# A change to a kernel

A Trainium2 kernel in raw Bass. Each change is traced through the code before it is run; then its result is given, and at the end why.

## The inputs

From the reference program:

~~~python
D_MODEL = 1024
BATCH = 1
SEQ = 256
DEPTH = 1
N_MEM = 256
MIX_WIDTH = D_MODEL
ML_HEADS = 4
ML_WIDTH = MIX_WIDTH // 2
ML_HEAD_DIM = ML_WIDTH // ML_HEADS
ML_CHUNK = 64
ML_CONV = 4
SWA_HEAD_DIM = 64
SWA_WIDTH = MIX_WIDTH - ML_WIDTH
SWA_HEADS = SWA_WIDTH // SWA_HEAD_DIM
SWA_KV_HEADS = SWA_HEADS // 4
SWA_GROUP = SWA_HEADS // SWA_KV_HEADS
SWA_KV_WIDTH = SWA_KV_HEADS * SWA_HEAD_DIM
WINDOW = 128
BLOCK = 128
REL_BUCKETS = 32
REL_MAX_DIST = 128
XA_HEADS = 4
XA_HEAD_DIM = D_MODEL // XA_HEADS
D_FF = 256 * ((8 * D_MODEL // 3 + 255) // 256)
FFN_CONV = 3
ALPHA = (2.0 * DEPTH) ** 0.25
BETA = (8.0 * DEPTH) ** -0.25
EPS = 1e-5
IN_SPLITS = (2 * ML_WIDTH, 3 * ML_WIDTH, 4 * ML_WIDTH, 4 * ML_WIDTH + ML_HEADS, 4 * ML_WIDTH + 2 * ML_HEADS, 4 * ML_WIDTH + 2 * ML_HEADS + SWA_WIDTH, 4 * ML_WIDTH + 2 * ML_HEADS + SWA_WIDTH + SWA_KV_WIDTH)
N_IN = IN_SPLITS[-1] + SWA_KV_WIDTH
f32 = jnp.float32
SC_WIDTH = D_MODEL // 4
SC_GROUPS = 4
SC_KERNEL = 3
def setup_inputs(seed=0):
    out = dict(first_inputs(seed))
    for name, value in second_inputs(seed + 1).items():
        if name != "x":
            out[name + "_2"] = value
    return out
def setup_inputs(seed=0):
    import zlib
    import numpy as np
    out = dict(_drawn_inputs(seed))
    spreads = {}
    factors = {'ml_conv_b': 8.0,
     'ml_i_bias': 42.468,
     'ml_norm_g': 4.99,
     'swa_sinks': 8.0,
     'ffn_conv_b': 5.156,
     'ssm_conv_b_2': 8.0,
     'ssm_d_2': 4.127,
     'ssm_norm_w_2': 5.217}
    for name, (base, spread) in spreads.items():
        noise = np.random.default_rng([zlib.crc32(name.encode()), seed]).standard_normal(out[name].shape)
        drawn = base * np.exp(spread * noise) if base else spread * noise
        out[name] = __import__('jax').numpy.asarray(drawn.astype(out[name].dtype))
    for name, factor in factors.items():
        out[name] = (out[name] * factor).astype(out[name].dtype)
    return out
~~~

## The kernel

This version passes the check below. Parts that the changes do not touch are left out, as marked.

~~~python
from contextlib import ExitStack
import numpy as np
import concourse.bass as bass
from concourse import mybir
F32 = mybir.dt.float32
F32R = mybir.dt.float32r
ALU = mybir.AluOpType
ACT = mybir.ActivationFunctionType
AX = mybir.AxisListType.X
T = 256
ALPHA = 2.0 ** 0.25
LN_EPS = 1e-5
RMS_EPS = 1e-6
BIG = 1e30
HALF = 4
NRAW = 6
NHL = 4
AHEAD = 3
VEC = {}
def _vec_layout():
    at = 0
# ... lines 22 to 31 left out
CON = {"ident": 0, "mneg": 128, "mstrict": 256, "tri": 384, "ones": 512, "o128": 640, "o256": 768,
       "o1024": 896}
NC_ = 897
class Queue:
    def __init__(self, sem):
        self.sem, self.n, self.todo, self.seen = sem, 0, [], {}
    def wait(self, *tokens):
        need = {}
        for t in tokens:
            if t is not None:
                k = id(t[0])
                if t[1] > self.seen.get(k, 0) and t[1] > need.get(k, (None, 0))[1]:
                    need[k] = t
        for k, (sem, v) in need.items():
            self.seen[k] = v
            self.todo.append(lambda e, s=sem, v=v: e.wait_ge(s, v))
    def do(self, fn, *tokens, inc=True):
        self.wait(*tokens)
        if not inc:
            self.todo.append(fn)
            return None
        self.n += 1
        self.todo.append(lambda e: fn(e).then_inc(self.sem, 1))
        return (self.sem, self.n)
    def now(self):
        return (self.sem, self.n)
class Bank:
    def __init__(self, ap):
        self.ap, self.free, self.held = ap, [], False
class Banks:
    def __init__(self, banks):
        self.banks, self.i = banks, 0
    def get(self):
        while True:
            b = self.banks[self.i % len(self.banks)]
            self.i += 1
            if not b.held:
                return b
def build(nc, A, out):
    with ExitStack() as ctx:
        def sb(name, cols, dt=F32):
            return ctx.enter_context(nc.sbuf_tensor(name, [128, cols], dt))
        def sem(name):
            return ctx.enter_context(nc.semaphore(name))
        PE, AC, DV, SP, GP = (Queue(sem(n)) for n in ("s_pe", "s_act", "s_dve", "s_sp", "s_pool"))
        con = sb("con", NC_)
        vec = sb("vec", NV)
        raw = sb("raw", NRAW * 1024)
# ... lines 80 to 87 stand in the diff
        st = sb("st", 4 * T)[:, :].rearrange("p (a t) -> p a t", t=T)
        FA_N = 60 * 256
        FA = sb("FA", FA_N)
        SMALL = sb("small", 448)
        CB = sb("cb", 1024)
        bk = [Bank(ctx.enter_context(nc.psum_tensor(f"ps{i}", [128, 512], F32))[:, :]) for i in range(8)]
        lin, att = Banks(bk[0:3]), Banks(bk[3:8])
        ROWS = [SQ[:, i // 2, (i % 2) * T:(i % 2 + 1) * T] for i in range(4)] + [st[:, i, :] for i in range(3)]
        at = [0]
        def fa(blocks):
            v = FA[:, at[0] * 256:(at[0] + blocks) * 256]
            at[0] += blocks
            assert at[0] * 256 <= FA_N, at[0]
            return v
        def fat(blocks):
            return fa(blocks).rearrange("p (k t) -> p k t", t=T)
        def C(name, n=128, p=128):
            return con[0:p, CON[name]:CON[name] + n]
        def V(name, i=0, n=1, p=128):
            return vec[0:p, VEC[name] + i:VEC[name] + i + n]
        def act(o, i, f, *w, **kw):
            return AC.do(lambda e: e.activation(o, i, f, **kw), *w)
        def tt(o, a, b, op, *w):
            return DV.do(lambda e: e.tensor_tensor(o, a, b, op), *w)
        def ts(o, a, s1, s2, op0, op1, *w):
            if op1 is None:
                return DV.do(lambda e: e.tensor_scalar(o, a, s1, None, op0), *w)
            return DV.do(lambda e: e.tensor_scalar(o, a, s1, s2, op0, op1), *w)
        def stt(o, a, s, b, op0, op1, *w):
            return DV.do(lambda e: e.scalar_tensor_tensor(out=o, in0=a, scalar=s, in1=b, op0=op0, op1=op1), *w)
        def copy(o, i, *w):
            return DV.do(lambda e: e.tensor_copy(o, i), *w)
        def recip(o, i, *w):
            return DV.do(lambda e: e.reciprocal(o, i), *w)
# ... lines 122 to 124 left out
        def mm(o, l, r, *w, start=True, stop=True, inc=False):
            return PE.do(lambda e: e.matmul(o, l, r, start=start, stop=stop, skip_group_check=True), *w, inc=inc)
# ... lines 127 to 129 left out
        def dma(o, i, *w, s=None, q=None):
# ... lines 131 to 134 left out
            q.wait(*w)
            q.todo.append(lambda e: e.dma_start(o, i).then_inc(s, 16))
# ... lines 137 to 150 left out
        def add(key, w, c0, kt, mod=0, spread=False):
            for k0 in range(0, kt, HALF):
                n = min(HALF, kt - k0)
                plan.append(((key, k0), plain(w, c0, k0, n), n, True))
                if spread and mod:
                    add_mod(1)
                    mod -= 1
            add_mod(mod)
        def add2(key, w, c0, key1, w1, c1, kt=8, mod=0):
# ... lines 160 to 163 left out
        def add_wide(key, w, c0, kt, mod=0):
            for k0 in range(0, kt, 2):
                part = (slice(0, 128), slice(0, 2), slice(0, 512),
                        w[k0 * 128:(k0 + 2) * 128, c0:c0 + 512].rearrange("(k p) c -> p k c", p=128))
                plan.append(((key, k0), [part], 2, "wide"))
            add_mod(mod)
        w_in, w_out, w2 = A["w_in"], A["w_out"], A["w_in_2"]
# ... lines 171 to 173 left out
        add(("o", 0), w_in, 1536, 8, mod=0)
        add(("skv", 0), w_in, 2568, 8, mod=0)
        for c in range(2):
            for k0 in (0, 4):
                parts = [(slice(0, 128), slice(0, 4), slice(128 * g, 128 * g + 128),
                          w_in[k0 * 128:(k0 + 4) * 128, 2056 + 256 * g + 128 * c:2056 + 256 * g + 128 * c + 128]
                          .rearrange("(k p) c -> p k c", p=128)) for g in range(2)]
                plan.append(((("sq", c), k0), parts, 4, "pairs"))
        add(("o", 1), w_in, 1792, 8, mod=0)
        for k0 in (0, 4):
# ... lines 184 to 192 stand in the diff
                      w_out[512 + 256 * g:768 + 256 * g, 256 * c:256 * c + 256]
                      .rearrange("(j p) c -> p j c", p=64)) for g in range(2)]
            plan.append(((("wout", c), 4), parts, 4, True))
            add_mod(int(c < 3))
        add2(("xq", 0), A["xa_wq"], 0, ("xq", 1), A["xa_wq"], 256, mod=1)
        for c in (2, 3):
            add(("xq", c), A["xa_wq"], 256 * c, 8, mod=1)
        for c in range(4):
            add(("xo", c), A["xa_wo"], 256 * c, 8)
        for c in range(11):
            if c == 0:
                add2(("up", 0), A["ffn_w_up"], 0, ("up", 11), A["ffn_w_up"], 2816)
                continue
# ... lines 206 to 218 stand in the diff
        for c in range(4, 10):
            add(("gl", c), w2, 2824 + 256 * c, 8, mod=int(c > 5))
        for c in range(4):
            add(("yb", c), A["w_sb_out"], 256 * c, 2)
            if c < 2:
                add(("gl", 10 + c), w2, 2824 + 256 * (10 + c), 8)
        for c in range(4):
            add(("yc", c), A["w_ssm_out"], 256 * c, 4)
        add2(("wo", 0), A["w_o"], 0, ("wo", 1), A["w_o"], 256)
        for c in (2, 3):
# ... lines 229 to 241 left out
        hfree = [[] for _ in range(NHL)]
# ... lines 243 to 251 left out
        def load():
# ... lines 253 to 258 left out
            for ps, ks, cs, src in plan[i][1] if plan[i][3] is not None else ():
                rval[s] += 16
                dma(rawv(s, plan[i][3])[ps, ks, cs], src, *rfree[s], s=rsem[s])
# ... lines 262 to 265 left out
        t_vec = dma(vec[:, :], A["vecs"])
        t_con = dma(con[:, :], A["consts"])
        t_cb = dma(CB[:, :], bass.AP(tensor=A["c"].tensor, offset=0, ap=[[0, 128], [1, 1024]]))
        MOD = SMALL[:, 168:424]
        GM = MOD[:, 72:104]
        def mod_step(g, w, t):
            col = MOD[:, g:g + 1]
# ... lines 273 to 326 left out
        def weights(key, k0):
            i = take(key, k0)
            h, a, b = where[i]
            kind = plan[i][3]
            return h, hlv(hir, h, kind), hlv(lor, h, kind), a, b
        class Inp:
            def __init__(self, hi, lo):
                self.hi, self.lo, self.tok, self.free = hi, lo, {}, []
            def put(self, k, n, src, *w):
                a = act(self.hi[:, k:k + n, :], src, ACT.Copy, *w, *self.free)
                b = tt(self.lo[:, k:k + n, :], src, self.hi[:, k:k + n, :].bitcast(F32), ALU.subtract,
                       a, *w, *self.free)
                for j in range(k, k + n):
                    self.tok[j] = (a, b)
                return b
        def three(o, lh, ll, rh, rl, start, stop, low=None):
            mm(o, lh, rh, start=start, stop=False)
            a, b = (ll, rh), (lh, rl)
            mm(o, *a, start=False, stop=False)
            PE.wait(low)
            return PE.do(lambda e: e.matmul(o, *b, start=False, stop=stop, skip_group_check=True), inc=stop)
        def run(g):
            while True:
                try:
                    next(g)
                except StopIteration as e:
                    return e.value
        def linears(keys, kt, x, outs=None):
            return run(linears_g(keys, kt, x, outs))
        def linears_g(keys, kt, x, outs=None):
            bs = [lin.get() for _ in keys]
# ... lines 358 to 360 left out
            first = [True] * len(keys)
            done = [None] * len(keys)
            for b in bs:
                PE.wait(*b.free)
            for k0 in range(0, kt, HALF):
                n = min(HALF, kt - k0)
                ws = [weights(key, k0) for key in keys]
                for k in range(n):
                    kk = k0 + k
                    last = kk == kt - 1
                    for c, (h, hi, lo, ta, tb) in enumerate(ws):
                        PE.wait(ta, tb, x.tok[kk][0])
                        if oo[c][0][1] == "t":
                            PE.wait(x.tok[kk][1])
# ... lines 375 to 384 left out
                        if k == n - 1:
                            if not last:
                                fn = PE.todo.pop()
# ... lines 388 to 393 left out
        def wide_g(key, kt, x):
            bs = [lin.get() for _ in range(2)]
            done = [None] * 2
            for k0 in range(0, kt, 2):
                h, hi, lo, ta, tb = weights(key, k0)
                for k in range(2):
                    kk = k0 + k
                    PE.wait(ta, tb, *x.tok[kk])
                    for m in range(2):
                        if kk == 0:
                            PE.wait(*bs[m].free)
                        tk = slice(m * 128, m * 128 + 128)
                        done[m] = three(bs[m].ap, x.hi[:, kk, tk], x.lo[:, kk, tk], hi[:, k, :], lo[:, k, :], kk == 0, kk == kt - 1)
                hfree[h] = [PE.do(PE.todo.pop()) if done[1] is None else done[1]]
# ... lines 408 to 413 stand in the diff
            r = yield from linears_g([key], kt, x, outs)
            return r[0]
        def wide2(ap):
            return ap.rearrange("p (b t) -> p b t", t=T)
        xin = Inp(INH, INL)
        for t, (k, n) in zip(t_xs, ((0, 2), (2, 2), (4, 4))):
            xin.put(k, n, X[:, k:k + n, :], t)
            if k == 0:
                stage()
        def split(name, *w):
            src, hi, lo = vec[:, VEC[name]:VEC[name] + 64], HIH[:, 20, 0:64], HIL[:, 20, 0:64]
# ... lines 425 to 442 left out
        base = at[0]
        QK = fat(8)
# ... lines 445 to 452 left out
        def bias_table():
# ... lines 454 to 460 left out
            sv = nc.dram_tensor("toeplitz", [16, 8, 384], F32).ap()
            t = dma(sv.rearrange("r h n -> (r h) n"), gv, t, q=GP)
            ts_ = []
            for i in range(8):
                src = bass.AP(tensor=sv.tensor, offset=127 - 16 * i, ap=[[8 * 384 - 1, 16], [384, 8], [1, 256]])
# ... lines 466 to 473 left out
        for c in range(4):
# ... lines 475 to 482 left out
            if c == 1:
                g = lin.get()
                PE.wait(*g.free, *tw)
# ... lines 486 to 510 left out
        got = {}
# ... lines 512 to 546 left out
        at[0] = tmp0
# ... lines 548 to 551 left out
        PE.wait(t9, t_con, *b.free)
        for m in range(2):
            t = tr(b.ap[:, 4 * m:4 * m + 4], U[:, m * 128:m * 128 + 128], con[0:4, 0:4], inc=(m == 1))
        PE.wait(t_fm)
# ... lines 556 to 560 left out
        b.free = [t_uc, t_em]
# ... lines 562 to 567 left out
        def mlstm(hp):
# ... lines 569 to 572 left out
            PE.wait(*bm.free, t10)
# ... lines 574 to 587 left out
            PE.wait(*t_qk.values(), *b0.free)
            for h in range(2):
                t = mm(b0.ap[:, h * T:(h + 1) * T], QK[:, 4 + h0 + h, 0:128], QK[:, h0 + h, :], inc=h == 1)
            PE.wait(*b1.free)
# ... lines 592 to 600 left out
            PE.wait(tS, t_v, *bd.free)
# ... lines 602 to 608 left out
            PE.wait(*bn.free)
# ... lines 610 to 632 left out
            PE.wait(tq, *bv.free)
# ... lines 634 to 647 left out
        def swa(gg, at0, fr, bo):
            at[0] = at0
            LG = fa(6).rearrange("p (j n) -> p j n", j=4)
# ... lines 651 to 655 left out
            PE.wait(*b0.free, got["sq"], got["skv"])
# ... lines 657 to 661 left out
            for jj in range(2):
                b1 = att.get()
                PE.wait(*b1.free)
# ... lines 665 to 693 left out
            for x in range(3):
                bt = att.get()
                PE.wait(*bt.free, tpr)
# ... lines 697 to 701 left out
            PE.wait(tpt, *bo[0].free, *bo[1].free)
# ... lines 703 to 728 left out
        for _ in fill:
            pass
        def resid(c, b, t, alpha=ALPHA):
            xc = X[:, 2 * c:2 * c + 2, :]
            t = stt(xc, xc, alpha, wide2(b.ap), ALU.mult, ALU.add, t, t_x)
            b.free = [t]
            return t
        sqf = [[], []]
        stb = {}
        sumf = [[]]
        XS_SUM = st[:, 0:2, :]
        DG = st[:, 2:4, :].rearrange("p a (m n) -> p a m n", m=2)
        SN = SMALL[:, 424:436]
        o1024 = con[:, CON["o1024"]:CON["o1024"] + 1]
        def preload(fn):
            act(SN[0:1, 11:12], con[0:1, CON["ones"]:CON["ones"] + 1], fn, t_con)
        def part(a, q, i, *w):
            b, n = stb["b"].ap, stb["n"]
            for which, v in ((0, a), (1, q)):
                if v is None:
                    continue
                PE.wait(w[which])
                for m in range(2):
                    col = (2 * which + m) * n + i
                    t = mm(b[:, col:col + 1], v[:, m * 128:(m + 1) * 128], o1024, inc=m == 1)
            return t
        def open_stats(n):
            stb["b"], stb["n"] = att.get(), n
            PE.wait(t_con, *stb["b"].free)
        def stats(c, src, t, mean):
            sq = SQ[:, int(c > 0), :].rearrange("p (b t) -> p b t", t=T)
            q = act(sq, src, ACT.Square, t, *sqf[int(c > 0)])
            if c == 0:
                stb["q"], stb["m"] = q, t
                return q
            if c < 3:
                stb["q"] = tt(SQ[:, 0, :], SQ[:, 0, :], SQ[:, 1, :], ALU.add, q, stb["q"])
                sqf[1] = [stb["q"]]
                if mean:
                    prev = X[:, 0:2, :] if c == 1 else XS_SUM
                    stb["m"] = tt(XS_SUM, prev, src, ALU.add, t, stb["m"], *sumf[0])
                if c == 2:
                    tq = tt(SQ[:, 0, 0:T], SQ[:, 0, 0:T], SQ[:, 0, T:2 * T], ALU.add, stb["q"])
                    tm = tt(st[:, 0, :], st[:, 0, :], st[:, 1, :], ALU.add, stb["m"]) if mean else None
                    def early():
                        open_stats(2)
                        sqf[0] = sumf[0] = [part(st[:, 0, :] if mean else None, SQ[:, 0, 0:T], 0, tm, tq)]
                    stb["early"] = early
                    preload(ACT.Sqrt)
                return tq if c == 2 else stb["q"]
            stb["early"]()
            tm = tt(st[:, 1, :], src[:, 0, :], src[:, 1, :], ALU.add, t) if mean else None
            tq = tt(SQ[:, 1, 0:T], SQ[:, 1, 0:T], SQ[:, 1, T:2 * T], ALU.add, q)
            t = part(st[:, 1, :] if mean else None, SQ[:, 1, 0:T], 1, tm, tq)
# ... lines 783 to 794 stand in the diff
        def finish(mean, eps, t):
            low = None
            if plan[staged[0]:] and plan[staged[0]][3] is True and hfree[nhl[0] % NHL] is not None:
                low = stage(later=True)
            b, n = stb["b"], stb["n"]
            bm = None
            lo = 0 if mean else 2
            a = DV.do(lambda e: e.tensor_reduce(SN[:, lo:4], b.ap[:, lo * n:4 * n].rearrange("p (c i) -> p c i", i=n), AX,
                                                ALU.add), t)
            b.free = [a]
            if mean:
                a = tt(SN[:, 8:10], SN[:, 0:2], SN[:, 0:2], ALU.mult, a)
                a = stt(SN[:, 2:4], SN[:, 2:4], eps, SN[:, 8:10], ALU.add, ALU.subtract, a)
                a = ts(SN[:, 2:4], SN[:, 2:4], eps, None, ALU.max, None, a)
            else:
                a = ts(SN[:, 2:4], SN[:, 2:4], eps, None, ALU.add, None, a)
            q = act(SN[:, 4:6], SN[:, 2:4], ACT.Sqrt, a)
            if mean:
                bm = spread(SN[:, 0:2], 0)
            recip(SN[:, 6:8], SN[:, 4:6], q)
            br = spread(SN[:, 6:8], 1)
            if low:
                low()
            return bm, br
        UNITS = ((0, 1), (1, 1), (2, 2), (4, 2), (6, 2))
        def over(ap, n):
            return ap.unsqueeze(1).to_broadcast([128, n, T])
        def apply(bm, br, src, dst, gcol, bcol, inp, *w, dfree=None, square=None, ready=None):
            br, tr_ = br
            pend, held, fin = None, [], {}
# ... lines 825 to 871 left out
        def layer_norm(gn, bn, inp, t, square=None):
            bm, br = finish(True, LN_EPS, t)
            xs = lambda k, n: X[:, k:k + n, :]
            return apply(bm, br, xs, xs, lambda k: V(gn, k), lambda k: V(bn, k), inp, square=square)
# ... lines 876 to 880 left out
        x1.free = [PE.now()]
        layer_norm("ln1_g", "ln1_b", x1, t)
        at[0] = base
        QC = fat(8)
        PX = fa(4).rearrange("p (s n m) -> p s n m", s=2, n=2)
        PY = fa(4).rearrange("p (s m q) -> p s m q", s=2, m=2)
        SX = SMALL[:, 40:168]
        ph = [PE.now(), DV.now(), AC.now()]
        tqc = []
        two = linears([("xq", 0), ("xq", 1)], 8, x1)
# ... lines 891 to 895 left out
        oc.free = [PE.now()]
        OCF = fat(8)
        def xattn():
# ... lines 899 to 902 left out
            for i in range(6):
                if i < 4:
                    h = i
                    b = att.get()
                    PE.wait(*b.free, tqc[h], *t_kc)
# ... lines 908 to 919 left out
                    for n in range(2):
                        t2_ = ts(PX[:, h % 2, n, :], PX[:, h % 2, n, :], rsx[:, n:n + 1], None, ALU.mult, None, t)
                    lg[h] = t2_
                if 1 <= i < 5:
                    h = i - 1
                    b = att.get()
                    PE.wait(*b.free, lg[h])
# ... lines 927 to 933 left out
                if i >= 2:
                    h = i - 2
                    b = att.get()
                    PE.wait(*b.free, pr[h])
# ... lines 938 to 946 left out
        for _ in xattn():
# ... lines 948 to 953 left out
        x2.free = [PE.now()]
        layer_norm("ln2_g", "ln2_b", x2, t)
        at[0] = base
# ... lines 957 to 960 left out
        hid = Inp(HIH, HIL)
        hid.free = [PE.now()]
        two = linears([("up", 0), ("up", 11)], 8, x2)
        late = None
# ... lines 965 to 968 left out
        for c in range(11):
            s = c % NG
            b, t = linear(("up", c), 8, x2) if c else two[0]
            m = hid_mul(*late) if late else None
            tc = conv2(GA[s], b.ap, 3, "ffn_conv_w", "ffn_conv_b", 44, 2 * c, t, *gfree[s])
            b.free = tc
            if m:
                hid_put(*m)
            b, t = linear(("up", 11 + c), 8, x2) if c else two[1]
            tc2 = conv2(GB[s], b.ap, 3, "ffn_conv_w", "ffn_conv_b", 44, 22 + 2 * c, t, *gfree[s])
# ... lines 979 to 988 stand in the diff
                if p == 0:
                    open_stats(4)
                v = SQ[:, p % 2, 0:T]
                t = tt(v, v, SQ[:, p % 2, T:2 * T], ALU.add, h)
                sqp["t"] = part(None, v, p, None, t)
# ... lines 994 to 1025 stand in the diff
        V2 = fa(2).rearrange("p (m c) -> p m c", m=2)
        XS = fat(4)
        BCT = fat(2)
        XD = fa(4).rearrange("p (m c) -> p m c", m=2)
        sc_at = at[0]
        SCB, SCC = fat(2), fat(2)
        def ev(name, dst, func=None, got=None):
            b, t = got or linear((name, 2), 8, h1)
            if func is not None:
                t = act(dst, wide2(b.ap), func, t)
            else:
# ... lines 1037 to 1046 stand in the diff
            tdt = three(bdt.ap[0:8, 0:T], wh[:, k, :], wl[:, k, :], h1.hi[:, k, :], h1.lo[:, k, :], k == 0, k == 7)
        b, t = linear(("v", 2), 8, h1, lambda p: [
# ... lines 1049 to 1054 stand in the diff
            bdt.free = [t]
            t = act(aa, dt, ACT.Abs, t)
            t = act(ee, aa, ACT.Exp, t, scale=-1.0)
            ta = ts(uu, ee, 1.0, None, ALU.add, None, t)
            yield
            tl = act(aa, uu, ACT.Ln, ta)
            tb = stt(ee, uu, -1.0, ee, ALU.add, ALU.subtract, ta)
            tb2 = recip(uu, uu, tb, tl)
            tb3 = tt(ee, ee, uu, ALU.mult, tb2)
            t = tt(aa, aa, ee, ALU.subtract, tb3, tl)
# ... lines 1065 to 1075 left out
            PE.wait(*b.free, t_nac, t_dt)
# ... lines 1077 to 1086 left out
        silu = None
        for i, (n, dst) in enumerate((("xs0", XS[:, 0:2, :]), ("xs1", XS[:, 2:4, :]), ("bc", BCT))):
            b, t = linear((n, 2), 8, h1)
            tc = conv2(dst, b.ap, 4, "ssm_conv_w", "ssm_conv_b", 6, 2 * i, t)
            b.free = tc
            if silu:
                t_xs.append(silu())
            silu = lambda dst=dst, tc=tc: act(dst, dst, ACT.Silu, *tc)
            if i < 2:
                next(steps)
# ... lines 1097 to 1109 stand in the diff
            tcc[i] = ts(SCB[:, i, :], SCC[:, i, :], V("sc_conv_w", 2 * 2 + i), None, ALU.mult, None, t)
        for s_ in (1, 2):
            for i in range(2):
                tcc[i] = stt(SCB[:, i, s_:T], SCC[:, i, 0:T - s_], V("sc_conv_w", (2 - s_) * 2 + i), SCB[:, i, s_:T],
                             ALU.mult, ALU.add, tcc[i])
        b, t2_ = linear(("scb", 2), 8, h1)
        t = tt(SCB, SCB, wide2(b.ap), ALU.mult, *tcc, t2_)
        b.free = [t]
        t_ya = ya.put(0, 2, SCB, t)
        t_dt, t_ac, t_dc = got["dt"]
# ... lines 1120 to 1122 left out
        GLS = fat(16)
        t_gl = {}
        t_br = {}
        def gates():
            def gate(c):
                b, t = yield from linear_g(("gl", c), 8, h1)
                dst = GLS[:, 2 * c:2 * c + 2, :] if c < 8 else GLC[:, 2 * c - 16:2 * c - 14, :]
# ... lines 1130 to 1132 left out
            def branch(key, c, x, g):
                b, t = yield from linear_g((key, c), 2, x)
                dst = GLS[:, 2 * g:2 * g + 2, :]
# ... lines 1136 to 1150 left out
        ZT = fa(3).rearrange("p (h n) -> p h n", h=2)
        LK = fa(3).rearrange("p (h n) -> p h n", h=2)
        LM = fa(3).rearrange("p (h n) -> p h n", h=2)
        GLC = fat(8)
        def sbreak():
            fr = []
            ms = C("mstrict").unsqueeze(1).to_broadcast([128, 2, 128])
            for hp in range(2):
                b0 = [att.get(), att.get()]
                for h in range(2):
                    P = slice(64 * h, 64 * h + 64)
                    PE.wait(*b0[h].free, t_q2, t_k2)
# ... lines 1163 to 1178 left out
                PE.wait(*br.free, tlm)
# ... lines 1180 to 1192 left out
                PE.wait(*bo.free, t, t_v2)
# ... lines 1194 to 1206 left out
        def ssm_values():
            for m in range(2):
                b = att.get()
                PE.wait(*b.free, *t_xs)
# ... lines 1211 to 1217 left out
        def ssm_scores(gi, *w):
            P = slice(64 * gi, 64 * gi + 64)
            b = att.get()
            PE.wait(*b.free)
# ... lines 1222 to 1225 left out
        def ssm_pair(gi, hp, AR, n, *w):
            h0 = 4 * gi + 2 * hp
            b = att.get()
            PE.wait(*b.free, t_ac)
# ... lines 1230 to 1242 left out
            PE.wait(*bo.free, t, got["xd"])
            for h in range(2):
                P2_ = slice(64 * h, 64 * h + 64)
                cs = slice((h0 + h) * 64, (h0 + h) * 64 + 64)
# ... lines 1247 to 1254 left out
        def ssm_norm(gi):
# ... lines 1256 to 1259 left out
            PE.wait(*b.free, tq)
# ... lines 1261 to 1264 left out
            for k in range(2):
                t2_ = stt(XS[:, 2 * gi + k, :], XS[:, 2 * gi + k, :], V("ssm_norm_w", 2 * gi + k), Z[:, 2 * gi, :],
# ... lines 1267 to 1269 left out
        def ssm_first():
            yield from ssm_values()
            ssm_scores(0)
            yield from ssm_pair(0, 0, AR0, 2, t_ya)
            yield from ssm_pair(0, 1, AR0, 2, got["pair", 0, 0][1])
            yield from ssm_norm(0)
        fill = gates()
        rotate([sbreak(), ssm_first()], fill)
        ssm_scores(1, got["pair", 0, 1][0])
        rotate([ssm_pair(1, 0, AR0, 2, got["pair", 0, 1][1]), ssm_pair(1, 1, ZT, 1, PE.now(), DV.now(), AC.now())], fill)
        rotate([ssm_norm(1)], fill)
# ... lines 1281 to 1287 stand in the diff
            t = tt(SGC, SGC, wide2(b.ap), ALU.mult, t, t_gl[8 + c])
            b.free = [t]
            t = tt(SGC, GLS[:, 2 * c:2 * c + 2, :], SGC, ALU.add, t, t_br[c])
            if c:
                mg.put(*done)
            done = (2 * c, 2, SGC, t)
        mg.put(*done)
        at[0] = base2
        MO = fat(8)
        mof = [PE.now(), DV.now(), AC.now()]
        def post(key, kt, inp, gi, waits, last):
            two = linears([(key, 0), (key, 1)], kt, inp) if kt == 8 else []
            for c in range(4):
                b, t = two[c] if c < len(two) else linear((key, c), kt, inp)
                ts_ = stats(c, wide2(b.ap), t, False)
                for i in range(2):
                    k = 2 * c + i
                    tm_ = act(MO[:, k, :], b.ap[:, i * T:(i + 1) * T], ACT.Copy, t, t_gm, *waits, scale=GM[:, gi + k:gi + k + 1])
# ... lines 1306 to 1308 left out
            for c in range(4):
                m2 = MO[:, 2 * c:2 * c + 2, :]
                a = tt(m2, m2, over(br.ap[:, 0:T], 2), ALU.mult, t, tm_)
                br.free = [a]
                xc = X[:, 2 * c:2 * c + 2, :]
                a2 = tt(xc, m2, xc, ALU.add, a)
                outs.append(a2)
                if not last:
                    s_ = SQ[:, c % 2, :].rearrange("p (b t) -> p b t", t=T)
                    h = act(s_, X[:, 2 * c:2 * c + 2, :], ACT.Square, a2, *sqf[c % 2])
                    fold()
                    sqp["fold"] = c, h
# ... lines 1321 to 1326 stand in the diff
        o = post("wo", 8, mg, 16, mof, False)
        h2 = Inp(INH, INL)
        h2.free = [PE.now()]
        HB = MO[:, 0:4, :]
        hb_free[:] = [[DV.now()]] * 2
        fold()
        t_x3 = {k: o[k // 2] for k in range(8)}
        pre_norm(8, 24, h2, sqp["t"])
        at[0] = base2 + 8
# ... lines 1336 to 1338 left out
        hd.free = [PE.now()]
        two = linears([("fi", 0), ("fi", 11)], 8, h2)
# ... lines 1341 to 1352 left out
        t_gm = tt(GM[:, 24:32], MOD[:, 40:48], V("g_post_ffn", n=8), ALU.mult, mod_bias(40, 48))
        o = post("fo", 22, hd, 24, mof, True)
        SP.wait(*o)
# ... lines 1356 to 1358 left out
        def _(e):
# ... lines 1360 to 1362 left out
        def _(e):
# ... lines 1364 to 1366 left out
        def _(e):
# ... lines 1368 to 1370 left out
        def _(e):
# ... lines 1372 to 1374 left out
        def _(e):
# ... lines 1376 to 1443 left out
~~~

## The check

Each version is built for the chip and then run in the instruction-level simulator with its race detector on. The run must end, and the outputs must be finite and agree with the reference within bounds. A version can fail by a data race, a semaphore race, a deadlock, NaN or inf, wrong values, a read of memory that it has not written, or a refusal by the build. The simulator fills memory that was never written with NaN and refuses most reads of bytes that still belong to an earlier tile.

## Change 1, to the kernel above

~~~diff
--- before.py
+++ after.py
@@ -80,8 +80,10 @@
         hir = sb("hir", NHL * 1024, F32R)
         lor = sb("lor", NHL * 1024, F32R)
         X = sb("X", 2048)[:, :].rearrange("p (k t) -> p k t", t=T)
-        INH = sb("INH", 2048, F32R)[:, :].rearrange("p (k t) -> p k t", t=T)
-        INL = sb("INL", 2048, F32R)[:, :].rearrange("p (k t) -> p k t", t=T)
+        TE = T + 4
+        INHX = sb("INH", 8 * TE, F32R)[:, :].rearrange("p (k t) -> p k t", t=TE)
+        INLX = sb("INL", 8 * TE, F32R)[:, :].rearrange("p (k t) -> p k t", t=TE)
+        INH, INL = INHX[:, :, 0:T], INLX[:, :, 0:T]
         HIH = sb("HIH", 22 * T, F32R)[:, :].rearrange("p (k t) -> p k t", t=T)
         HIL = sb("HIL", 22 * T, F32R)[:, :].rearrange("p (k t) -> p k t", t=T)
         SQ = sb("SQ", 1024)[:, :].rearrange("p (a n) -> p a n", a=2)
@@ -184,9 +186,9 @@
             plan.append(((("mem", 0), k0), [(slice(0, 128), slice(0, 4), slice(0, 256),
                          A["memT"][k0 * 128:(k0 + 4) * 128, :].rearrange("(k p) t -> p k t", p=128))], 4, False))
         for c in range(4):
-            add(("kv", c), A["xa_wkv"], 256 * c, 8, mod=1)
+            add(("kv", c), A["xa_wkv"], 256 * c, 8, mod=2)
         for c in range(2):
-            add_wide(("kv", 4 + c), A["xa_wkv"], 1024 + 512 * c, 8, mod=2)
+            add_wide(("kv", 4 + c), A["xa_wkv"], 1024 + 512 * c, 8, mod=3)
         for c in range(4):
             plan.append(((("wout", c), 0), plain(w_out, 256 * c, 0, 4), 4, True))
             parts = [(slice(64 * g, 64 * g + 64), slice(0, 4), slice(0, 256),
@@ -206,13 +208,13 @@
             add(("up", c), A["ffn_w_up"], 256 * c, 8)
             add(("up", 11 + c), A["ffn_w_up"], 2816 + 256 * c, 8)
         for c in range(4):
-            add(("down", c), A["ffn_w_down"], 256 * c, 22, mod=3, spread=True)
+            add(("down", c), A["ffn_w_down"], 256 * c, 22, mod=2 - c % 2, spread=True)
         P2 = {"scb": 0, "scc": 256, "scx": 512, "q": 768, "k": 1024, "v": 1280, "z0": 1536, "z1": 1792,
               "xs0": 2048, "xs1": 2304, "bc": 2560}
         assert mods[0] >= 16, mods
         add2(("q", 2), w2, P2["q"], ("k", 2), w2, P2["k"])
-        for n in ("v", "xs0", "xs1", "bc", "scc", "scx", "scb", "z0", "z1"):
-            add((n, 2), w2, P2[n], 8, mod=int(n[0] in "sz"))
+        for n in ("scc", "scx", "v", "xs0", "xs1", "bc", "scb", "z0", "z1"):
+            add((n, 2), w2, P2[n], 8, mod=int(n in ("xs0", "xs1", "scb", "z0", "z1")))
         for c in range(4):
             add(("gl", c), w2, 2824 + 256 * c, 8)
             add(("ya", c), A["w_sc_out"], 256 * c, 2)
@@ -408,6 +410,48 @@
                 if k0 + 2 < kt:
                     yield
             return list(zip(bs, done))
+        class Late(Inp):
+            def __init__(self, hi, lo, n):
+                super().__init__(hi, lo)
+                self.n, self.ext = n, []
+            def put_scaled(self, k, src, g, *w):
+                a = act(self.hi[:, k, 0:T], src, ACT.Copy, *w, *self.free, scale=g)
+                self.tok[k] = (a, stt(self.lo[:, k, 0:T], src, g, self.hi[:, k, 0:T].bitcast(F32), ALU.mult, ALU.subtract,
+                                      a, *w, *self.free))
+            def vector(self, i, src, *w):
+                h = self.hi[:, :, T + i:T + i + src.shape[2]]
+                a = act(h, src, ACT.Copy, *w, *self.free)
+                b = tt(self.lo[:, :, T + i:T + i + src.shape[2]], src, h.bitcast(F32), ALU.subtract, a, *w, *self.free)
+                self.ext = [a, b]
+        def late_g(keys, x):
+            bs = []
+            for c in range(len(keys)):
+                bs.append([])
+                for p in (lin, att):
+                    bs[c].append(p.get())
+                    bs[c][-1].held = True
+            done = [None] * len(keys)
+            PE.wait(*x.ext)
+            for k0 in (0, HALF):
+                ws = [weights(key, k0) for key in keys]
+                for k in range(HALF):
+                    kk = k0 + k
+                    for c, (h, hi, lo, ta, tb) in enumerate(ws):
+                        PE.wait(ta, tb, x.tok[kk][0])
+                        for j, b in enumerate(bs[c]):
+                            if kk == 0:
+                                PE.wait(*b.free)
+                            cs = slice(128 * j, 128 * j + 128)
+                            done[c] = three(b.ap[:, 0:T + x.n], hi[:, k, cs], lo[:, k, cs], x.hi[:, kk, 0:T + x.n],
+                                            x.lo[:, kk, 0:T + x.n], kk == 0, kk == 7, x.tok[kk][1])
+                        if k == HALF - 1:
+                            hfree[h] = [done[c] if kk == 7 else PE.do(PE.todo.pop())]
+                    if kk < 7:
+                        yield
+            return list(zip(bs, done))
+        def steps_of(g, n):
+            for _ in range(n):
+                next(g)
         def linear(key, kt, x, outs=None):
             return linears([key], kt, x, outs)[0]
         def linear_g(key, kt, x, outs=None):
@@ -783,12 +827,13 @@
             sqf[1] = [t]
             sumf[0] = [t]
             return t
+        def diag(v, i):
+            return tt(DG[:, i, :, :], C("ident").unsqueeze(1).to_broadcast([128, 2, 128]),
+                      v.unsqueeze(2).to_broadcast([128, 2, 128]), ALU.mult, DV.now(), t_con, *dgf[i])
         def spread(v, i):
-            dg = DG[:, i, :, :]
-            t = tt(dg, C("ident").unsqueeze(1).to_broadcast([128, 2, 128]), v.unsqueeze(2).to_broadcast([128, 2, 128]),
-                   ALU.mult, DV.now(), t_con, *dgf[i])
+            t = diag(v, i)
             b = att.get()
-            t = mm(b.ap[:, 0:T], C("ones"), dg.rearrange("p m n -> p (m n)"), t, *b.free, inc=True)
+            t = mm(b.ap[:, 0:T], C("ones"), DG[:, i, :, :].rearrange("p m n -> p (m n)"), t, *b.free, inc=True)
             dgf[i] = [t]
             return b, t
         dgf = [[], []]
@@ -979,10 +1024,6 @@
             b.free = tc2
             late = (c, act(GA[s], GA[s], ACT.Gelu_apprx_tanh, *tc), tc2)
         hid_put(*hid_mul(*late))
-        for c in range(4):
-            b, t = linear(("down", c), 22, hid)
-            t = resid(c, b, t)
-            t = stats(c, X[:, 2 * c:2 * c + 2, :], t, True)
         def fold():
             if sqp["fold"]:
                 p, h = sqp["fold"]
@@ -994,32 +1035,183 @@
                 sqf[p % 2] = [sqp["t"]]
                 sqp["fold"] = None
         sqp = {"fold": None}
-        def square3(k, n, d, t):
-            b = k // 2 % 2
-            s_ = SQ[:, b, (k % 2) * T:(k % 2 + n) * T].rearrange("p (b t) -> p b t", t=T)
-            for i in range(n):
-                h = act(s_[:, i, :], d[:, i, :], ACT.Square, t, *sqf[b], scale=V("ln3_g", k + i), bias=V("ln3_b", k + i))
-            if k % 2 or n == 2:
-                fold()
-                sqp["fold"] = k // 2, h
-            return h
-        t_x3 = layer_norm("ln3_g", "ln3_b", None, t, square3)
-        at[0] = 0
-        ph = [PE.now(), DV.now(), AC.now()]
         def mod_bias(a, b):
             return tt(MOD[:, a:b], MOD[:, a:b], V("mod_b", a, b - a), ALU.add, DV.now())
+        FR = SMALL[:, 328:424]
+        GG, BG, G2, GBN, CST = FR[:, 0:8], FR[:, 8:16], FR[:, 16:24], FR[:, 24:32], FR[:, 32:35]
+        MV = FR[:, 36:42].rearrange("p (k j) -> p k j", j=3)
+        CH = FR[:, 42:66]
+        ones1 = con[:, CON["ones"]:CON["ones"] + 1]
+        g3, b3 = V("ln3_g", n=8), V("ln3_b", n=8)
         t_gm = stt(GM[:, 0:8], MOD[:, 8:16], 1.0, V("g_pre_mix", n=8), ALU.add, ALU.mult, mod_bias(0, 16))
-        HB = fat(4)
-        hb_free = [[], []]
-        def pre_norm(gi, si, inp, t):
-            _, br = finish(False, RMS_EPS, t)
-            for fn in sqp.pop("rest", ()):
-                fn()
-            apply(None, br, lambda k, n: X[:, k:k + n, :], lambda k, n: HB[:, k % 4:k % 4 + n, :],
-                  lambda k: GM[:, gi + k:gi + k + 1], lambda k: MOD[:, si + k:si + k + 1], inp, t_gm, dfree=hb_free, ready=t_x3)
-        h1 = Inp(INH, INL)
+        tt(GG, g3, GM[:, 0:8], ALU.mult, t_gm)
+        t_gg = tt(BG, b3, GM[:, 0:8], ALU.mult)
+        stt(G2, g3, 1.0 / 1024, g3, ALU.mult, ALU.mult)
+        stt(GBN, g3, 1.0 / 1024, b3, ALU.mult, ALU.mult)
+        DV.do(lambda e: e.memset(MV, 1.0 / 1024))
+        copy(MV[:, :, 1], G2[:, 6:8], DV.now())
+        copy(MV[:, :, 2], GBN[:, 6:8])
+        stt(CH[:, 0:8], b3, 1.0 / 1024, b3, ALU.mult, ALU.mult)
+        DV.do(lambda e: e.tensor_reduce(CST[:, 0:1], G2, AX, ALU.add), DV.now())
+        DV.do(lambda e: e.tensor_reduce(CST[:, 1:2], GBN, AX, ALU.add))
+        t_cs = DV.do(lambda e: e.tensor_reduce(CST[:, 2:3], CH[:, 0:8], AX, ALU.add))
+        xg = Late(INHX, INLX, 4)
+        xg.free = [PE.now()]
+        xg.vector(0, GG.unsqueeze(2), t_gg)
+        xg.vector(1, BG.unsqueeze(2), t_gg)
+        xg.vector(2, MOD[:, 0:8].unsqueeze(2).to_broadcast([128, 8, 2]), t_gg)
+        at[0] = base + 12
+        A1, A2 = fa(1), fa(1)
+        QGA, QGT = fat(2), fat(2)
+        HB = fat(8)
+        ph = [PE.now(), DV.now(), AC.now()]
+        sb3 = att.get()
+        sb3.held = True
+        Y3 = sb3.ap[:, 0:10].rearrange("p (m j) -> p m j", j=5)
+        def col(m, j, n, lhs, rhs, first, last):
+            return mm(Y3[:, m, j:j + n], lhs[:, m * 128:(m + 1) * 128], rhs, start=first, stop=last, inc=last)
+        b = att.get()
+        t_cs = copy(CST, b.ap[:, 0:3], mm(b.ap[:, 0:3], C("ones"), CST, t_cs, *b.free, inc=True))
+        b.free = [t_cs]
+        t_q = t_m = t_a = t_g = None
+        for c in range(4):
+            b, t = linear(("down", c), 22, hid)
+            t = resid(c, b, t)
+            xc = X[:, 2 * c:2 * c + 2, :]
+            sq = SQ[:, int(c > 0), :].rearrange("p (b t) -> p b t", t=T)
+            qg = QGT if c else QGA
+            q = act(sq, xc, ACT.Square, t, *sqf[int(c > 0)])
+            for i in range(2):
+                g = act(qg[:, i, :], xc[:, i, :], ACT.Square, t, t_g, *ph, scale=V("ln3_g", 2 * c + i))
+            if c < 3:
+                for i in range(2):
+                    k = 2 * c + i
+                    for dst, co in ((A1, G2), (A2, GBN)):
+                        if k:
+                            t_a = stt(dst, X[:, k, :], co[:, k:k + 1], dst, ALU.mult, ALU.add, t, DV.now())
+                        else:
+                            t_a = ts(dst, X[:, k, :], co[:, k:k + 1], None, ALU.mult, None, t, t_cs, *ph)
+            if c in (1, 2):
+                t_q = tt(SQ[:, 0, :], SQ[:, 0, :], SQ[:, 1, :], ALU.add, q, t_q)
+                sqf[1] = [t_q]
+                prev = X[:, 0:2, :] if c == 1 else XS_SUM
+                t_m = tt(XS_SUM, prev, xc, ALU.add, t, t_m, *sumf[0])
+                t_g = tt(QGA, QGA, QGT, ALU.add, g)
+            if c == 2:
+                t_q = tt(SQ[:, 0, 0:T], SQ[:, 0, 0:T], SQ[:, 0, T:2 * T], ALU.add, t_q)
+                t_m = tt(st[:, 0, :], st[:, 0, :], st[:, 1, :], ALU.add, t_m)
+                t_s = tt(QGA[:, 0, :], QGA[:, 0, :], QGA[:, 1, :], ALU.add, t_g)
+                preload(ACT.Sqrt)
+            if c == 3:
+                q3, g3_, x3_ = q, g, t
+            for k in (2 * c, 2 * c + 1):
+                xg.put_scaled(k, X[:, k, :], GG[:, k:k + 1], t, t_gg)
+        def sums():
+            PE.wait(*sb3.free, t_q, t_m, t_s, t_a, t_con)
+            for m in range(2):
+                col(m, 0, 1, st[:, 0, :], o1024, True, False)
+                col(m, 1, 1, A1, ones1, True, False)
+                col(m, 2, 1, A2, ones1, True, False)
+                col(m, 3, 1, SQ[:, 0, 0:T], o1024, True, False)
+                col(m, 4, 1, QGA[:, 0, :], o1024, True, False)
+            PE.wait(x3_)
+            for m in range(2):
+                for i in range(2):
+                    col(m, 0, 3, X[:, 6 + i, :], MV[:, i, :], False, False)
+            PE.wait(q3, g3_)
+            for m in range(2):
+                for i in range(2):
+                    col(m, 3, 1, SQ[:, 1, i * T:(i + 1) * T], o1024, False, False)
+                    t = col(m, 4, 1, QGT[:, i, :], o1024, False, i == 1)
+            sqf[0] = sqf[1] = sumf[0] = [t]
+            return t
+        def rows3(t):
+            y = CH[:, 0:10].rearrange("p (m j) -> p m j", j=5)
+            m_, q_, b_, e_, p_ = (y[:, :, j] for j in range(5))
+            mm2, r, r2, s0 = (CH[:, 10 + 2 * i:12 + 2 * i] for i in range(4))
+            a = copy(y, Y3, t)
+            sb3.free, sb3.held = [a], False
+            tt(mm2, m_, m_, ALU.mult, a)
+            stt(e_, e_, LN_EPS, mm2, ALU.add, ALU.subtract)
+            a = ts(e_, e_, LN_EPS, None, ALU.max, None)
+            a = act(s0, e_, ACT.Sqrt, a)
+            tm = diag(m_, 0)
+            tt(q_, q_, m_, ALU.mult)
+            stt(p_, q_, -2.0, p_, ALU.mult, ALU.add)
+            stt(p_, mm2, CST[:, 0:1], p_, ALU.mult, ALU.add)
+            stt(b_, m_, CST[:, 1:2], b_, ALU.mult, ALU.subtract)
+            recip(r, s0, a)
+            tr_ = diag(r, 1)
+            tt(p_, p_, r, ALU.mult)
+            stt(p_, b_, -2.0, p_, ALU.mult, ALU.add)
+            tt(p_, p_, r, ALU.mult)
+            ts(p_, p_, CST[:, 2:3], RMS_EPS, ALU.add, ALU.add)
+            a = ts(p_, p_, RMS_EPS, None, ALU.max, None)
+            a = act(s0, p_, ACT.Sqrt, a)
+            recip(r2, s0, a)
+            return tm, tr_, r2
+        MB, RB = st[:, 0, :], st[:, 1, :]
+        def rows_out(ts_):
+            b = att.get()
+            PE.wait(*b.free)
+            for i in range(2):
+                t = mm(b.ap[:, i * T:(i + 1) * T], C("ones"), DG[:, i, :, :].rearrange("p m n -> p (m n)"), ts_[i], inc=i == 1)
+            dgf[0] = dgf[1] = [t]
+            t = act(st[:, 0:2, :], wide2(b.ap), ACT.Copy, t)
+            b.free = [t]
+            return t
+        h1 = Inp(HIH[:, 8:16, :], HIL[:, 8:16, :])
         h1.free = [PE.now()]
-        pre_norm(0, 0, h1, sqp["t"])
+        g = late_g([("q", 2), ("k", 2)], xg)
+        steps_of(g, 2)
+        t_sum = sums()
+        tm, tr_, r2 = rows3(t_sum)
+        steps_of(g, 3)
+        t_rows = rows_out((tm, tr_))
+        t_r2 = diag(r2, 0)
+        t_d = []
+        for c in range(4):
+            xc, d = X[:, 2 * c:2 * c + 2, :], HB[:, 2 * c:2 * c + 2, :]
+            t = tt(d, xc, over(MB, 2), ALU.subtract, t_rows, *ph)
+            t = tt(d, d, over(RB, 2), ALU.mult, t)
+            t_d.append([act(X[:, k, :], HB[:, k, :], ACT.Identity, t, t_vec, scale=V("ln3_g", k), bias=V("ln3_b", k))
+                        for k in (2 * c, 2 * c + 1)][1])
+            if c == 0:
+                steps_of(g, 1)
+                b2 = att.get()
+                b2.held = True
+                t_r2 = mm(b2.ap[:, 0:T], C("ones"), DG[:, 0, :, :].rearrange("p m n -> p (m n)"), t_r2, *b2.free, inc=True)
+                dgf[0] = [t_r2]
+                R2 = b2.ap[:, 0:T]
+        units = run(g)
+        def centre(i, unit, dst):
+            bs, t = unit
+            vs = [FR[:, 66 + 6 * i + 3 * j:69 + 6 * i + 3 * j] for j in range(2)]
+            for j, b in enumerate(bs):
+                a = copy(vs[j], b.ap[:, T:T + 3], t)
+                a = stt(dst[:, j, :], MB, vs[j][:, 0:1], b.ap[:, 0:T], ALU.mult, ALU.subtract, a, t_rows, *ph)
+                b.free, b.held = [a], False
+            return vs, tt(dst, dst, over(RB, 2), ALU.mult, a)
+        def settle(vs, a, dst):
+            for j in range(2):
+                a = stt(dst[:, j, :], dst[:, j, :], vs[j][:, 1:2], R2, ALU.subtract, ALU.mult, a, t_r2)
+                t = act(dst[:, j, :], dst[:, j, :], ACT.Identity, a, scale=-1.0, bias=vs[j][:, 2:3])
+            return t
+        def h1_put(c):
+            k = 2 * c
+            d = HB[:, k:k + 2, :]
+            a = tt(d, X[:, k:k + 2, :], over(R2, 2), ALU.mult, t_d[c], t_r2)
+            for i in range(2):
+                h = act(h1.hi[:, k + i, :], HB[:, k + i, :], ACT.Identity, a, t_gm, *h1.free,
+                        scale=GM[:, k + i:k + i + 1], bias=MOD[:, k + i:k + i + 1])
+            for i in range(2):
+                x = act(HB[:, k + i, :], HB[:, k + i, :], ACT.Identity, a, scale=GM[:, k + i:k + i + 1], bias=MOD[:, k + i:k + i + 1])
+            return h, x
+        def h1_low(c, h, x):
+            k = 2 * c
+            t = tt(h1.lo[:, k:k + 2, :], HB[:, k:k + 2, :], h1.hi[:, k:k + 2, :].bitcast(F32), ALU.subtract, h, x, *h1.free)
+            for i in range(2):
+                h1.tok[k + i] = (h, t)
         at[0] = base2 = 0
         Z = fat(4)
         Q2, K2 = fat(2), fat(2)
@@ -1037,10 +1229,26 @@
                 t = copy(dst, wide2(b.ap), t)
             b.free = [t]
             return t
+        SCX = SCB
+        late = late_g([("scc", 2)], xg)
+        steps_of(late, 2)
+        cq = [centre(i, units[i], dst) for i, dst in enumerate((Q2, K2))]
+        p0 = h1_put(0)
+        p1 = h1_put(1)
+        h1_low(0, *p0)
+        p2 = h1_put(2)
+        h1_low(1, *p1)
+        units = run(late)
+        late = late_g([("scx", 2)], xg)
+        steps_of(late, 2)
+        cs_ = centre(2, units[0], SCC)
+        p3 = h1_put(3)
+        h1_low(2, *p2)
+        h1_low(3, *p3)
+        t_q2 = settle(*cq[0], Q2)
+        t_k2 = settle(*cq[1], K2)
+        units = run(late)
         wh, wl, tw = split("w_dt", PE.now())
-        two = linears([("q", 2), ("k", 2)], 8, h1)
-        t_q2 = ev("q", Q2, got=two[0])
-        t_k2 = ev("k", K2, got=two[1])
         bdt = lin.get()
         PE.wait(*bdt.free, *tw)
         for k in range(8):
@@ -1049,6 +1257,9 @@
             (p[:, 256 * m:256 * m + 256], "t", m, lambda w, k: w[:, k, :]) for m in range(2)])
         t_v2 = copy(V2, wide2(b.ap), t)
         b.free = [t_v2]
+        t_scc = settle(*cs_, SCC)
+        t_scx = settle(*centre(3, units[0], SCX), SCX)
+        b2.held, b2.free = False, [DV.now()]
         dt, aa, ee, uu, ac, nac, one = (v[0:8, :] for v in ROWS)
         def dt_chain():
             t = ts(dt, bdt.ap[0:8, 0:T], V("dtb", p=8), None, ALU.add, None, tdt)
@@ -1097,13 +1308,8 @@
         ya = Inp(HIH[:, 0:2, :], HIL[:, 0:2, :])
         yb = Inp(HIH[:, 2:4, :], HIL[:, 2:4, :])
         yc = Inp(HIH[:, 4:8, :], HIL[:, 4:8, :])
-        b, t = linear(("scc", 2), 8, h1)
-        t = copy(SCC, wide2(b.ap), t)
-        b.free = [t]
         t_xs.append(silu())
-        b, t2_ = linear(("scx", 2), 8, h1)
-        t = tt(SCC, SCC, wide2(b.ap), ALU.mult, t, t2_)
-        b.free = [t]
+        t = tt(SCC, SCC, SCX, ALU.mult, t_scc, t_scx)
         next(steps)
         tcc = [None, None]
         for i in range(2):
@@ -1281,7 +1487,7 @@
         for _ in fill:
             pass
         at[0] = tmp3
-        mg = Inp(HIH[:, 8:16, :], HIL[:, 8:16, :])
+        mg = Inp(INH, INL)
         for c in range(4):
             SGC = GLC[:, 2 * c:2 * c + 2, :]
             b, t = linear(("yc", c), 4, yc)
@@ -1321,6 +1527,13 @@
                 if last:
                     outs[-1] = dma(out.rearrange("(k p) t -> p k t", p=128)[:, 2 * c:2 * c + 2, :], X[:, 2 * c:2 * c + 2, :], a2)
             return outs
+        hb_free = [[], []]
+        def pre_norm(gi, si, inp, t):
+            _, br = finish(False, RMS_EPS, t)
+            for fn in sqp.pop("rest", ()):
+                fn()
+            apply(None, br, lambda k, n: X[:, k:k + n, :], lambda k, n: HB[:, k % 4:k % 4 + n, :],
+                  lambda k: GM[:, gi + k:gi + k + 1], lambda k: MOD[:, si + k:si + k + 1], inp, t_gm, dfree=hb_free, ready=t_x3)
         t_md = mod_bias(16, 40)
         stt(GM[:, 8:16], MOD[:, 32:40], 1.0, V("g_pre_ffn", n=8), ALU.add, ALU.mult, t_md)
         t_gm = tt(GM[:, 16:24], MOD[:, 16:24], V("g_post_mix", n=8), ALU.mult, t_md)
~~~

### Trace

1. The hunks in order.
   - INH/INL become [128, 8×260] fp32r, with INH and INL as views of columns 0:256.
   - The modulation plan moves: kv 2 and 3, down `2 - c % 2`, and scc/scx are loaded first.
   - `Late` and `late_g` take one lin and one att bank per key, held, with 260 columns each.
   - `spread` is split into `diag` plus a matmul.
   - The down loop, square3 and pre_norm are replaced by a fused block. It uses FR (SMALL 328:424), A1, A2, QGA, QGT, HB, PSUM bank `sb3`, `sums`, `rows3`, `rows_out`, `centre`, `settle` and `h1_put`. h1 moves to HIH 8:16.
   - q, k, scc and scx go through `late_g`, and SCX aliases SCB.
   - The old scc/scx linears go, mg moves to INH/INL, and pre_norm moves down.

2. Space: INH and INL grow by 8×4×4 = 128 bytes per partition each, 256 bytes in all. FA stays at 60 blocks; the fused block ends at base+26. The values of `base` and `NV` are left out, so no total can be formed.

3. Plan counts: old kv used 4×1 + 2×2 = 8 mod steps and down 4×3 = 12. New kv uses 4×2 + 2×3 = 14 and down 2+1+2+1 = 6. Both total 20. In the next list, xs0, xs1, z0, z1 (4 steps) become xs0, xs1, scb, z0, z1 (5). The assert `mods[0] >= 16` sees the same total. The order q, k, scc, scx, v, xs0 matches the consumption order.

4. Is every column of the 260-wide operand written? `vector(0, …)` writes 256, `vector(1, …)` writes 257, and `vector(2, …)` with shape [128, 8, 2] writes 258:260. `put_scaled` fills 0:256 for k = 0..7. `self.ext` keeps only the last pair, but the Act and Vector counts are cumulative. 260 fp32 is 1040 bytes, inside one 2 KiB bank. This closes at `PE.wait(*x.ext)`.

5. Does `late_g` end properly? It yields for kk = 0..6, seven times. For q/k the steps are 2, 3 and 1, so `run(g)` meets the seventh yield and then the return. For scc and scx, two steps and then `run` finish likewise.

6. Can `get()` spin for ever on held banks? q/k hold two lin and two att banks; sb3 brings att to three of five. `rows3` frees sb3, `rows_out` takes one of the others, and b2 is then held. scc takes the third lin bank and a fourth att bank before `centre` frees q and k. No further lin.get comes in between. Then scx, bdt and v use the three lin banks in turn, and `centre(3, …)` frees scx before xs0. No spin appears.

7. `sums()`, with real columns. All ten regions are in one bank, `sb3.ap[:, 0:10]`, on 128 output partitions. The first loop issues `start=True` for m=0, j=0..4, then m=1, j=0..4. These groups remain open: `stop=False`, and more is added later. The Trainium skill's PSUM page states that a first_mm matmul clears the written bits, not the data, of the whole 2 KiB bank on each quadrant written. After the tenth start only column 9 (m=1, j=4) has its bit set.

8. Next, `col(m, 0, 3, X[:, 6 + i, :], MV[:, i, :], False, False)`: for m=0, i=0, bits 0:3 are clear, so the contributions of tiles 0..5 are overwritten; i=1 then adds. m=1 does the same to columns 5:8. Columns 3, 4 and 8 follow in the third loop; column 9 alone accumulates. `part` writes each tile sum to its own column and finish adds them with `tensor_reduce`, so it never reopens a group. The mean, variance and RMS sums therefore hold only two of eight tiles: finite but wrong.

9. `rows3`, waits on the Vector queue. `tt`, `stt`, `ts` and `recip` wait only for the tokens passed; `Queue.do` adds nothing.
   - `tt(mm2, m_, m_, ALU.mult, a)` writes mm2.
   - `stt(e_, e_, LN_EPS, mm2, ALU.add, ALU.subtract)` reads mm2 at once, with no token.
   - `a = ts(e_, e_, LN_EPS, None, ALU.max, None)` reads e_, again with none.

   Is a wait present from elsewhere? The last Vector token waited on is `a`, the copy before mm2, so the count for mm2 is never awaited.

10. Does the in-order queue order them? The Trainium skill's Vector engine page says the drain between two Vector instructions does not make a same-engine read-after-write safe, and that a semaphore or an intervening operation removes the stale read. Here write and read are adjacent. The kernel otherwise passes such tokens: finish writes `a = tt(SN[:, 8:10], …)` and then `stt(…, a)`, and the new A1 loop passes `DV.now()`. The omission repeats after `diag(m_, 0)`: q_ into p_, p_ into p_, then p_ three more times after `diag(r, 1)`, and `recip(r2, s0, a)` feeds `diag(r2, 0)`. Only that last one is covered, by the `DV.now()` in `diag`.

11. Could this belong to the hang or semaphore class instead? In `rows3` every count still rises by one per instruction and every waited value is reached. What is unordered is the SMALL bytes at mm2, e_ and p_.

12. Remaining places.
    - `rows_out` has Act write st 0:2 after a Tensor token that follows the sums reads.
    - `centre` reads PSUM through a single tensor input, with MB in SBUF, and passes `a` and `t_rows`.
    - R2 in b2 is read by Vector only; the bank is released with `b2.free = [DV.now()]`.
    - The algebra of `settle` gives ((y − m·gw)·r + bw)·r2 + mod, as needed.
    - mg in INH is written after tokens that follow the last scx matmul.
    - HB at base+18 against SCC at blocks 22..24 depends on the omitted `base`; no claim rests on it.

13. Weighing. Two faults stand. The rows3 reads have no ordering on any schedule and are met while the program runs, so the race detector should report them at `stt(e_, …)`. The cleared written bits in `sums` give wrong values, which show only when the outputs are compared. The forecast is a data race first; if the detector accepts Vector program order as ordering, wrong values would follow from step 8.

Verdict before the run: it fails with a data race (chance of passing: 7 in 100).

### Result

The version failed with a data race.

~~~text
RaceCondition: Single-core race (core 0)
READ(small) without proper synchronization with prior op WRITE(small) which is DVE instruction #569, but this READ is only synchronized with DVE instructions through #568.
Prior Instruction I-10626 : DVE TensorTensor wait:S[s_dve]>=568 out=[dt.float32@small_set+380:[[448, 128], [1, 2]]] in=[dt.float32@small_set+370:[[448, 128], [5, 2]], dt.float32@small_set+370:[[448, 128], [5, 2]]] op=AluOpType.mult  update:S[s_dve]++1
Current Instruction I-10627 : DVE TensorScalarPtr out=[dt.float32@small_set+373:[[448, 128], [5, 2]]] in=[dt.float32@small_set+373:[[448, 128], [5, 2]], 0.00001, dt.float32@small_set+380:[[448, 128], [1, 2]]] op0=AluOpType.add reverse0=False op1=AluOpType.subtract reverse1=False apply_transpose=False is_tensor_scalar_addr=False is_scalar_tensor_tensor=True is_tensor_tensor_scan=False negate_second_output=False  update:S[s_dve]++1
~~~

## Trying a fix

Step 9 found this: the #569 write at small+380 is `mm2`, and `stt(e_, e_, …)` at small+373 is synchronized only through #568. Each dependent read in `rows3` needs its producer's token. The patch also mends steps 7 and 8, keeping one start in bank `sb3`.

~~~diff
--- before.py
+++ after.py
@@ -1110,9 +1110,9 @@
             PE.wait(*sb3.free, t_q, t_m, t_s, t_a, t_con)
             for m in range(2):
-                col(m, 0, 1, st[:, 0, :], o1024, True, False)
-                col(m, 1, 1, A1, ones1, True, False)
-                col(m, 2, 1, A2, ones1, True, False)
-                col(m, 3, 1, SQ[:, 0, 0:T], o1024, True, False)
-                col(m, 4, 1, QGA[:, 0, :], o1024, True, False)
+                col(m, 0, 1, st[:, 0, :], o1024, m == 0, False)
+                col(m, 1, 1, A1, ones1, False, False)
+                col(m, 2, 1, A2, ones1, False, False)
+                col(m, 3, 1, SQ[:, 0, 0:T], o1024, False, False)
+                col(m, 4, 1, QGA[:, 0, :], o1024, False, False)
             PE.wait(x3_)
             for m in range(2):
@@ -1132,20 +1132,20 @@
             a = copy(y, Y3, t)
             sb3.free, sb3.held = [a], False
-            tt(mm2, m_, m_, ALU.mult, a)
-            stt(e_, e_, LN_EPS, mm2, ALU.add, ALU.subtract)
-            a = ts(e_, e_, LN_EPS, None, ALU.max, None)
+            a = tt(mm2, m_, m_, ALU.mult, a)
+            a = stt(e_, e_, LN_EPS, mm2, ALU.add, ALU.subtract, a)
+            a = ts(e_, e_, LN_EPS, None, ALU.max, None, a)
             a = act(s0, e_, ACT.Sqrt, a)
             tm = diag(m_, 0)
-            tt(q_, q_, m_, ALU.mult)
-            stt(p_, q_, -2.0, p_, ALU.mult, ALU.add)
-            stt(p_, mm2, CST[:, 0:1], p_, ALU.mult, ALU.add)
+            p = tt(q_, q_, m_, ALU.mult)
+            p = stt(p_, q_, -2.0, p_, ALU.mult, ALU.add, p)
+            stt(p_, mm2, CST[:, 0:1], p_, ALU.mult, ALU.add, p)
             stt(b_, m_, CST[:, 1:2], b_, ALU.mult, ALU.subtract)
             recip(r, s0, a)
             tr_ = diag(r, 1)
-            tt(p_, p_, r, ALU.mult)
-            stt(p_, b_, -2.0, p_, ALU.mult, ALU.add)
-            tt(p_, p_, r, ALU.mult)
-            ts(p_, p_, CST[:, 2:3], RMS_EPS, ALU.add, ALU.add)
-            a = ts(p_, p_, RMS_EPS, None, ALU.max, None)
+            p = tt(p_, p_, r, ALU.mult)
+            p = stt(p_, b_, -2.0, p_, ALU.mult, ALU.add, p)
+            p = tt(p_, p_, r, ALU.mult, p)
+            p = ts(p_, p_, CST[:, 2:3], RMS_EPS, ALU.add, ALU.add, p)
+            a = ts(p_, p_, RMS_EPS, None, ALU.max, None, p)
             a = act(s0, p_, ACT.Sqrt, a)
             recip(r2, s0, a)
~~~

Every adjacent read in `rows3` now waits for its write, and `diag` covers the rest through `DV.now()`. The single start clears the bank's bits; the other nine columns then overwrite once and add afterwards. No count or space total changes, and each token is issued before its wait, so no deadlock is added. The remaining risk is a fault hidden behind the first race, in the late products or in block reuse that depends on the omitted `base`. Chance of passing: 77 in 100.

The patched version passed the check.

The run confirms that the set of edits passes; the patched version was not run on a chip. It cures the race and, by the rule of step 7, the cleared bits, without a wait beyond the Vector chain, and keeps all of the change. The start flags were not run alone, so their hunk is not proven. In the try's cause, "Each dependent read in `rows3` needs its producer's token" is too wide: the first `p = tt(p_, p_, r, ALU.mult)` gets none, since the `DV.now()` in `diag(r, 1)` covers it.

## Why change 1 failed

Vector order alone does not cover a same-engine read-after-write; a wait that covers the writer's completion, directly or through another engine, or an explicit drain, is needed. The detector enforces this, and the Trainium skill's Vector engine page states for trn2 that the drain between two Vector instructions does not make such a read safe. A chip is likely harmed too: that page measured stale reads between adjacent Vector instructions, and these outputs are two elements long. Not run on a chip. Before the change `rows3` did not exist; `finish` passes `a` from each step to the next.

The trace in hindsight. The forecast was right; step 9 decided it, naming the pair the message prints.

Step 3, "xs0, xs1, z0, z1 (4 steps)": `n[0] in "sz"` picks scc, scx, scb, z0, z1, five.

Step 8, "hold only two of eight tiles": column 9 keeps all eight, as steps 7 and 8 themselves say.

Step 9, "never awaited": the `DV.now()` in `diag(m_, 0)` awaits it, after the read.

Step 10, "p_ three more times": four uncovered reads follow `diag(r, 1)`.

Step 11, "the SMALL bytes at mm2, e_ and p_": q_ is unordered too, as step 10 says.

The result settles that the detector does not take Vector order as ordering. The start flags of step 7 are a second fault by the rule that step 7 gives, not run alone; the patched version sets start only at `m == 0` in the first column. Steps 2 and 12 left `base` open.

To carry over. When a chain of small Vector instructions is written through helpers that wait only for passed tokens, check that each one reading an earlier one's output waits for the writer's count, a later one or another engine's count that follows it, through a token, `DV.now()` or a wait already made on that queue, or stands behind an explicit drain. Where several accumulation groups are open at once in one PSUM bank and the same quadrants, check that only the first matmul issued there sets start.
